# A change to a kernel

A Trainium2 kernel in raw Bass. Each change is traced through the code before it is run; then its result is given, and at the end why.

## The inputs

From the reference program:

~~~python
D_MODEL = 2048
BATCH = 1
SEQ = 256
DEPTH = 2
HEAD_DIM = 128
N_HEADS = D_MODEL // HEAD_DIM
A_Q_HEADS = N_HEADS // 2
A_KV_HEADS = A_Q_HEADS // 4
A_HALF_WINDOW = 128
B_HEADS = N_HEADS - A_Q_HEADS
B_CONFIGS = ((128, 1), (512, 4), (2048, 16))
C_HEADS = N_HEADS
GRID_W = 64
NA_KH = 8
NA_KW = 16
RMS_EPS = 1e-5
NEG = -1e30
A_Q_COLS = A_Q_HEADS * HEAD_DIM
A_KV_COLS = A_KV_HEADS * HEAD_DIM
B_COLS = B_HEADS * HEAD_DIM
AB_WIDTH = A_Q_COLS + B_COLS
AB_SPLITS = (A_Q_COLS,
             A_Q_COLS + A_KV_COLS,
             A_Q_COLS + 2 * A_KV_COLS,
             A_Q_COLS + 2 * A_KV_COLS + B_COLS,
             A_Q_COLS + 2 * A_KV_COLS + 2 * B_COLS,
             A_Q_COLS + 2 * A_KV_COLS + 3 * B_COLS)
AB_IN_COLS = A_Q_COLS + 2 * A_KV_COLS + 3 * B_COLS + AB_WIDTH
C_WIDTH = C_HEADS * HEAD_DIM
C_IN_COLS = 4 * C_WIDTH
DEPTH_2 = 1
POOL_WINDOWS = (2, 4, 8, 16)
POOL_GROUPS = 4
POOL_GROUP_DIM = D_MODEL // 16
GDN_HEAD_DIM = 128
GDN_CONV = 4
def setup_inputs(seed=0):
    out = dict(first_inputs(seed))
    for name, value in second_inputs(seed + 1).items():
        if name != "x":
            out[name + "_2"] = value
    return out
def setup_inputs(seed=0):
    import zlib
    import numpy as np
    out = dict(_drawn_inputs(seed))
    spreads = {}
    factors = {'ln_ab': 7.675,
     'sink_a': 4.877,
     'ln_c': 8.0,
     'rpb_c': 4.262,
     'norm1_w_2': 3.823,
     'pool_b_2': 64.0,
     'gdn_norm_w_2': 23.605,
     'lru_conv_b_2': 10.573,
     'lru_ba_2': 200.0,
     'lru_bx_2': 198.16,
     'norm2_w_2': 12.386,
     'final_norm_w_2': 22.687,
     'pool_scale_2': 7.782}
    for name, (base, spread) in spreads.items():
        noise = np.random.default_rng([zlib.crc32(name.encode()), seed]).standard_normal(out[name].shape)
        drawn = base * np.exp(spread * noise) if base else spread * noise
        out[name] = __import__('jax').numpy.asarray(drawn.astype(out[name].dtype))
    for name, factor in factors.items():
        out[name] = (out[name] * factor).astype(out[name].dtype)
    return out
~~~

## The kernel

This version passes the check below. Parts that the changes do not touch are left out, as marked.

~~~python
from contextlib import ExitStack
import concourse.bass as bass
from concourse import mybir
F32, FR = mybir.dt.float32, mybir.dt.float32r
ALU, ACT, AX_X = mybir.AluOpType, mybir.ActivationFunctionType, mybir.AxisListType.X
P = 128
S = 256
D = 2048
NT = S // P
NK = D // P
PANEL = 512
QK = 4
# ... lines 13 to 20 left out
GDN_H = 6
# ... lines 22 to 24 left out
N_AB, N_OUT, N_C, N_IN2, N_FFN = 13, 4, 16, 10, 12
# ... lines 26 to 30 left out
AT_OUT2 = AT_IN2 + N_IN2
# ... lines 32 to 44 left out
LOW_FFN = LOW_IN2 + N_IN2
# ... lines 46 to 65 left out
    def link(self, ins):
        self.then(ins)
        self.wait()
def program(nc, a):
    ctx = ExitStack()
    with ctx:
# ... lines 72 to 98 left out
        aux = ctx.enter_context(nc.psum_tensor("aux", [P, 4, PANEL], F32))
# ... lines 100 to 129 left out
        conv_begun, conv_done, silu_done = sem("conv_begun"), sem("conv_done"), sem("silu_done")
# ... lines 131 to 136 left out
        sq_ready, ss_ready, ss_eps, ss_root, beta_ready = (
            sem(n) for n in ("sq_ready", "ss_ready", "ss_eps", "ss_root", "beta_ready"))
        gv_turned, gv_ready = sem("gv_turned"), sem("gv_ready")
        decay_in, decay_cum, decay_arg, decay_exp, gram_ready, gram_masked = (
            sem(n) for n in ("decay_in", "decay_cum", "decay_arg", "decay_exp", "gram_ready", "gram_masked"))
# ... lines 142 to 172 left out
        from_columns = lambda v: v.rearrange("p a (c r) -> p a r c", r=GRID_H)
        in_rows = lambda v: v.rearrange("p a (r c) -> p a r c", r=GRID_H)
        ss, var, std, rstd = small[:, 0:2], small[:, 2:4], small[:, 4:6], small[:, 6:8]
        parts = gates[:, 156:164].rearrange("p (t i) -> p t i", t=NT)
        parts_f = gates[:, 164:172].rearrange("p (t i) -> p t i", t=NT)
        ss_f, two_var, two_std, two_rstd = small[:, 20:22], small[:, 8:12], small[:, 12:16], small[:, 16:20]
        mx = lambda b: small[:, 8 + 8 * b:10 + 8 * b]
        nm = lambda b: small[:, 10 + 8 * b:12 + 8 * b]
        rs = lambda b: small[:, 12 + 8 * b:14 + 8 * b]
        es = lambda b: small[:, 14 + 8 * b:16 + 8 * b]
        den = lambda b: small[:, 24 + 4 * b:26 + 4 * b]
        rden = lambda b: small[:, 26 + 4 * b:28 + 4 * b]
        xt = proj[:, 48:64, :]
        lnf = proj[:, 48:56, :].rearrange("p a s -> p (a s)")
        final_gain = work[:, 16:24, :].rearrange("p a s -> p (a s)")
        by_token = lambda v: v.rearrange("p (t a) s -> p t (a s)", t=NT)
        x_f = by_token(proj[:, 0:16, :])
        late = lambda m: ff_x[:, 4 * m:4 * m + 4, :, :].rearrange("p k a s -> p k (a s)")
        LAST = slice((N_OUT - 1) * PANEL, N_OUT * PANEL)
        LEFT, PIECES = slice(0, 768), (slice(768, 1408), slice(1408, D))
        scaled_tokens = lambda n: token_scale[:].unsqueeze(1).broadcast_to([P, n, S])
        wide = lambda v: v.rearrange("p k n -> p (k n)").rearrange("p (k n) -> p k n", n=S)
        flipped = lambda p, by_token: sum(p > v for v in by_token) % 2
        ahead = lambda p, by_token: sum(p > v for v in by_token)
        by_head = lambda bank, t: acc[:, bank, t * PANEL:(t + 1) * PANEL].rearrange("p (a d) -> p a d", a=4)
        turned_v = lambda layer, n: layer == 0 and n == 0
        token_v = lambda layer, n: proj[:, value_tile(layer, n), :].rearrange("p (k d) -> p k d", k=NT)
        halves = lambda h: acc[:, h, :].rearrange("p (j a s) -> p j a s", j=2, a=2)
        tiles = lambda first, n: proj[:, first:first + n, :]
        blocks = lambda first, n: proj[:, first:first + n // 2, :].rearrange("p a (b s) -> p (a b) s", b=2)
        wblocks = lambda first, n: work[:, first:first + n // 2, :].rearrange("p a (b s) -> p (a b) s", b=2)
        consts = wblocks(20, 16)
        const = lambda i: consts[:, i, :]
        lru_w = wblocks(6, 12)
        counts = work[:, 12:16, :]
        pool_a, pool_b = work[:, 16:20, :], work[:, 0:3, :]
        gate_w = small[:, 64:256]
        flat_proj = proj[:].rearrange("p a s -> p (a s)")
        first_gain = flat_proj[:, 48 * S - NK:48 * S]
        gw_hi, gw_lo = ff_hi[:, 0, 0:192], ff_hi[:, 1, 0:192]
        gates_t = work[0:12, 5, :]
        inv_norm = lambda x: small[:, 8 + 8 * x:16 + 8 * x]
        eps = small[:, 62:63]
        by_head_tile = lambda v: v.rearrange("p (h t) -> p t h", t=NT)
        inv_q, inv_k = small[:, 8:20], by_head_tile(small[:, 20:32])
        go_norm, inv_q2 = small[:, 64:76], small[:, 76:88]
        decay_rows = lambda h: wblocks(26 + h % 2, 2)
        a_log, dt_bias, exp_a_log, c_neg, c_pos = (small[:, 32 + 6 * i:38 + 6 * i] for i in range(5))
        by_tile = lambda v: v.rearrange("p (t h) -> p t h", t=NT)
        g_x, g_u, g_w, g_eq, g_q, g_rc = (gates[:, 18 * i:18 * i + 18] for i in range(6))
        g_log, g_beta, g_cum, g_ncum = (by_tile(gates[:, 108 + 12 * i:120 + 12 * i]) for i in range(4))
        g_rest, g_nbeta = gates[:, 18:24], by_tile(gates[:, 36:48])
        g_beta1, g_beta2 = by_tile(gates[:, 54:66]), by_tile(gates[:, 66:78])
        bV = blocks(SPARE0, 12)
        gB, gX, gXT = blocks(Q0, 12), blocks(K0, 12), blocks(V0, 12)
# ... lines 228 to 233 stand in the diff
        half_bank = lambda g: (aux[:, 3, :] if g == 2 else acc_bank(2 + g)).rearrange("p (a b) -> p a b", a=4)
        upper, lower = slice(0, P // 2), slice(P // 2, P)
        x_bank = lambda g: acc_bank(0) if g == 0 else aux[:, 3, :]
        v_bank = lambda g: acc_bank((1, 0, 2)[g])
        def row_of(vector, n):
            return bass.AP(tensor=vector.tensor, offset=0, ap=[[0, P], [1, n]])
        block = ctx.enter_context(nc.Block())
        def paired(eng, n, body, straight=1):
            for i in range(straight):
                body(i, i % 2)
            pairs = (n - straight) // 2
            if pairs:
                with eng.Fori(0, pairs) as r:
                    body(2 * r + straight, straight % 2)
                    body(2 * r + (straight + 1), straight % 2 ^ 1)
            if n % 2 == 0:
                body(n - 1, 1)
        @block.sync
        def _(sp):
            def load(gp, dst, src, chunks=range(4)):
                for c in chunks:
                    sp.wait_ge(lo_ready, 4 * gp - 3 + c)
                    sp.dma_start(dst(c), src(c)).then_inc(raw_landed[c], 16)
            def up_piece(w, col):
                return lambda c: w[c % 2 * (D // 2):(c % 2 + 1) * (D // 2), bass.ds(col + c // 2 * S, S)
                                   ].rearrange("(k p) n -> p k n", p=P)
            def load_up(gp, w, col):
                load(gp, lambda c: wide(raw[:, c]), up_piece(w, col))
            def load_down(gp, w, col, row0=0, chunks=range(4)):
                load(gp, lambda c: raw[:, c], lambda c: w[bass.ds(row0 + c * 512, 512), bass.ds(col, PANEL)
                                                         ].rearrange("(k p) n -> p k n", p=P), chunks)
            def outs(w, gp0):
                with sp.Fori(0, N_OUT) as q:
                    load_down(q + gp0, w, q * PANEL)
            x_rows = a["x"].rearrange("(t p) d -> p t d", p=P)
            def load_x(i):
                cols = slice(i * PANEL, (i + 1) * PANEL)
                sp.dma_start(resid[:, :, cols], x_rows[:, :, cols]).then_inc(x_landed[i], 16)
            def load_middle():
                for out, src in (
                        (work[:, 20:26, :], a["mid_consts"]),
                        (consts[:, M_POOLW:M_POOLW + POOL_G, :], a["pool_w_2"].rearrange("g c d -> c g d")),
                        (lru_w[:, 0:LRU_B, :], a["lru_wa_2"].rearrange("g c d -> c g d")),
                        (lru_w[:, LRU_B:2 * LRU_B, :], a["lru_wx_2"].rearrange("g c d -> c g d")),
                        (counts, a["counts"])):
                    sp.dma_start(out, src).then_inc(mid_landed, 16)
            def load_small():
                for out, src in (
                        (gate_w.rearrange("p (k n) -> p k n", k=NK),
                         a["w_in_2"][:, IN2_GATES:IN2_GATES + 12].rearrange("(k p) n -> p k n", p=P)),
                        (a_log, row_of(a["gdn_a_log_2"], GDN_H)),
                        (dt_bias, row_of(a["gdn_dt_bias_2"], GDN_H))):
                    sp.dma_start(out, src).then_inc(mid_landed, 16)
            def load_first(c, k0, n, landed):
                row = c * 512 + k0 * P
# ... lines 289 to 316 left out
            for p, (col, _) in enumerate(AB_PANELS):
# ... lines 318 to 320 left out
                elif p > 1:
# ... lines 322 to 362 left out
        def _(act):
            chain = Chain(act, act_chain)
            copy = lambda out, in_, **k: nc.scalar.activation(out, in_, ACT.Copy, **k)
            def split(gp, c, first=False):
                act.wait_ge(raw_landed[c], 16 * gp + 16)
                if not first:
# ... lines 369 to 387 left out
            def out_panel(gp, between=None, last=False, begun=False):
                for c in range(4):
# ... lines 390 to 392 left out
                    elif not last:
# ... lines 394 to 495 left out
            def high(layer, j):
# ... lines 497 to 501 left out
            def finish(layer, gp):
                def between(c):
# ... lines 504 to 507 left out
                    elif c == 1:
                        silu(1)
                        silu(2)
                        high(layer, 0)
                    else:
                        high(layer, c - 1)
# ... lines 514 to 517 left out
                high(layer, 3)
            def mixers(p, c):
# ... lines 520 to 566 left out
                if at in (23, 28, 32, 36):
# ... lines 568 to 570 left out
                    f(q, q, ACT.Silu).then_inc(silu_done, 1)
                    if x < 3:
                        act.wait_ge(silu_done, x + 1)
# ... lines 574 to 576 left out
                if 6 <= p < 9 and c == 3:
                    act.wait_ge(ss_eps, p - 5)
                    f(inv_norm(p - 6), inv_norm(p - 6), ACT.Sqrt).then_inc(ss_root, 1)
                if p >= 7 and c == 1:
                    act.wait_ge(decay_arg, p - 6)
                    for h in (2 * (p - 7), 2 * (p - 7) + 1):
                        D_ = gram(h)
# ... lines 584 to 586 left out
                        for t in range(NT):
                            ins = f(gB[:, 2 * h + t, :], gB[:, 2 * h + t, :], ACT.Exp, bias=g_cum[:, t, h:h + 1])
                    ins.then_inc(decay_exp, 1)
            def middle():
# ... lines 591 to 593 left out
                f(tiles(CONV0 + 16, 2), tiles(CONV0 + 16, 2), ACT.Silu).then_inc(silu_done, 1)
# ... lines 595 to 597 left out
                copy(act_hi[:, POOL_G + GDN_H:NK, :], tiles(XR0, LRU_B)).then_inc(mid_hi, 1)
# ... lines 599 to 608 left out
                def first_product(r, g):
                    act.wait_ge(w1_ready, 3 * r + g + 1)
                    copy(gW1[:, 4 * g:4 * g + 4, :], bank4(aux[:, g, :])).then_inc(w1_out, 1)
                turned_inverse(0)
                beta_values(0)
                first_product(0, 0)
# ... lines 615 to 617 left out
                first_product(0, 1)
                first_product(0, 2)
                beta_values(2)
                act.wait_ge(evacuated, 2 * AT_OUT2)
                f(tiles(Z0, GDN_H), tiles(Z0, GDN_H), ACT.Silu).then_inc(silu_done, 1)
                with act.Fori(1, 5) as r:
                    for g in range(3):
                        first_product(r, g)
# ... lines 626 to 723 left out
            def last_of_x(c):
# ... lines 725 to 727 left out
                elif c == 3:
# ... lines 729 to 767 left out
            for p in range(N_IN2):
                panel(AT_IN2 + p, tile_pair(4 * IN2_PANELS[p]), lambda c: mixers(p, c), late=p == 0)
            middle()
# ... lines 771 to 774 left out
        def _(dve):
# ... lines 776 to 778 left out
            stt = nc.vector.scalar_tensor_tensor
# ... lines 780 to 798 left out
            def out_panel(gp, out, between=None, last=False, begun=False, before=None):
                for c in range(4):
# ... lines 801 to 808 left out
                    elif not last:
# ... lines 810 to 864 left out
            def two_norms(k):
# ... lines 866 to 871 left out
                stt(two_var[:, 2:4], ss_f, 1.0 / D, var, ALU.mult, ALU.add).then_inc(var_ready, 1)
# ... lines 873 to 875 left out
            def low_of_x(k, i, gain, x_hi, x_lo):
                dve.wait_ge(hi_act, 4 * k + i + 1)
                for j in range(4):
# ... lines 879 to 883 left out
                    ins = stt(out, x, params[:, gain + kb:gain + kb + 1], hi, ALU.mult, ALU.subtract)
# ... lines 885 to 896 left out
            def bias_and_max(layer, n, b):
# ... lines 898 to 909 left out
                stt(scores, s, SCALE, bias_, ALU.mult, ALU.add).then_inc(biased, 1)
# ... lines 911 to 939 left out
                            out_out(layer, n + b - 2)
                def before(c):
                    if c % 2 == 1:
                        normalise(layer, n + c // 2, c // 2)
                return {"between": between, "before": before}
            def gate(layer, j):
                dve.wait_ge(z_ready, 4 * layer + j + 1)
                if j == HEADS // 4 - 1:
                    dve.wait_ge(o_out, HEADS * (layer + 1))
                y = proj[:, 4 * j:4 * j + 4, :]
                tt(y, y, proj[:, Z_TILE + 4 * j:Z_TILE + 4 * j + 4, :], ALU.mult).then_inc(gated, 1)
            def low(layer, j):
                dve.wait_ge(y_hi, 4 * layer + j + 1)
                four = slice(4 * j, 4 * j + 4)
                out, y, hi = ff_lo[:, four, :], proj[:, four, :], ff_hi[:, four, :].bitcast(F32)
                if layer == 1:
                    out, y, hi = in_rows(out), from_columns(y), in_rows(hi)
                tt(out, y, hi, ALU.subtract).then_inc(y_lo, 1)
            def finish(layer, gp, n):
                def between(c):
                    if c == 0:
                        out_out(layer, HEADS - 2)
                        dve.wait_ge(o_out, HEADS * layer + 12)
                        gate(layer, 0)
                    elif c == 1:
                        gate(layer, 1)
                        low(layer, 0)
                    elif c == 2:
                        out_out(layer, HEADS - 1)
                        gate(layer, 2)
                        low(layer, 1)
                    else:
                        low(layer, 2)
                panel(gp, lambda h: to_tile(Z_TILE + 12, h, n), between)
                gate(layer, 3)
                low(layer, 3)
            def conv_rows(outs, ins_, taps, biases, n_taps, begun=0):
                for j in range(begun, n_taps):
                    for out, x, tap, bias_ in zip(outs, ins_, taps, biases):
                        w = tap(n_taps - 1 - j)
                        if j == 0 and bias_ is not None:
                            ins = ts(out, x, w, bias_, ALU.mult, ALU.add)
                        elif j == 0:
                            ins = ts(out, x, w, None, ALU.mult)
                        else:
                            ins = stt(out[:, j:S], x[:, 0:S - j], w, out[:, j:S], ALU.mult, ALU.add)
                    if j < n_taps - 1:
                        chain.link(ins)
                return ins
            def conv_lru(b):
                conv_rows([proj[:, SPARE0 + b, :]], [proj[:, XR0 + b, :]],
                          [lambda j: params[:, PR_LRU_CONV + 6 * j + b:PR_LRU_CONV + 6 * j + b + 1]],
                          [params[:, PR_LRU_CB + b:PR_LRU_CB + b + 1]], 4).then_inc(conv_done, 1)
            def conv_qkv(n):
                dve.wait_ge(conv_begun, n + 1)
# ... lines 995 to 1000 stand in the diff
                if c == 0 and p > 0:
                    dve.wait_ge(evacuated, 2 * (AT_IN2 + p))
                if (p, c) == (0, 0):
                    for t in range(NT):
                        ins = ts(resid[:, t, :], x_f[:, t, :], two_rstd[:, t:t + 1], None, ALU.mult)
                    ins.then_inc(resid_normed, 1)
                    dve.wait_ge(resid_normed, 1)
                if (p, c) == (0, 1):
                    dve.wait_ge(gw_high, 1)
                    tt(gw_lo, gate_w, gw_hi.bitcast(F32), ALU.subtract).then_inc(gw_low, 1)
                if (p, c) == (1, 1):
                    dve.wait_ge(gates_turned, 1)
                    ab = aux[:, 0, 2 * P:2 * P + 24].rearrange("p (t n) -> p t n", t=NT)
                    for t in range(NT):
                        stt(g_x[:, 6 * t:6 * t + 6], ab[:, t, 0:6], two_rstd[:, 2 + t:3 + t], dt_bias, ALU.mult, ALU.add)
                    chain.link(ts(g_x[:, 12:18], params[:, PR_LAM:PR_LAM + LRU_B], -1.0, None, ALU.mult))
                    chain.link(stt(g_eq, g_x, -1.0, g_x, ALU.mult, ALU.max))
                    ts(g_u, g_eq, -1.0, None, ALU.mult).then_inc(gates_x, 1)
                if (p, c) == (1, 2):
                    dve.wait_ge(gates_exp, 1)
                    chain.link(ts(g_w, g_u, 1.0, None, ALU.add))
                    chain.link(ts(g_eq, g_w, 1.0, None, ALU.is_equal))
                    stt(g_rc, g_w, -1.0, g_eq, ALU.add, ALU.add).then_inc(gates_w, 1)
                    dve.wait_ge(gates_w, 1)
                    chain.link(nc.vector.reciprocal(g_rc, g_rc))
                if (p, c) == (1, 3):
                    dve.wait_ge(gates_ln, 1)
                    chain.link(tt(g_q, g_q, g_u, ALU.mult))
                    tt(g_eq, g_eq, g_u, ALU.mult)
                    chain.link(tt(g_q, g_q, g_rc, ALU.mult))
                    chain.link(tt(g_q, g_q, g_eq, ALU.add))
                    chain.link(stt(g_x, g_x, 0.0, g_q, ALU.max, ALU.add))
                    for t in range(NT):
                        ins = stt(g_log[:, t, :], g_x[:, 6 * t:6 * t + 6], -1.0, exp_a_log, ALU.mult, ALU.mult)
                    ins.then_inc(gates_g, 1)
                    ts(c_neg, g_x[:, 12:18], -8.0, None, ALU.mult)
                    ts(c_pos, g_x[:, 12:18], 8.0, None, ALU.mult)
                if (p, c) == (2, 2):
                    dve.wait_ge(gates_cum, 1)
                    nc.vector.tensor_copy(g_cum, by_tile(aux[:, 0, 64:76]))
                    ts(g_ncum, by_tile(aux[:, 0, 64:76]), -1.0, None, ALU.mult)
                    nc.vector.tensor_copy(g_rest, aux[:, 0, 80:86]).then_inc(gates_ready, 1)
                if (p, c) == (2, 1):
                    dve.wait_ge(pool_mm, 1)
                    for g in range(POOL_G):
                        ins = ts(proj[:, U0 + g, :], aux[:, 2 + g // 2, (g % 2) * S:(g % 2 + 1) * S],
                                 params[:, PR_PB + g:PR_PB + g + 1], params[:, PR_PS + g:PR_PS + g + 1],
                                 ALU.add, ALU.mult)
                    ins.then_inc(pool_y, 1)
                if 8 <= at < 8 + LRU_B:
                    conv_lru(at - 8)
                if (p, c) == (4, 2):
                    dve.wait_ge(lru_ab, 1)
                    chain.link(tt(m2, lru_a, lru_a, ALU.mult))
                    stt(m2, m2, 1.0, work[:, 0:LRU_B, :], ALU.add, ALU.mult).then_inc(lru_m2, 1)
                if (p, c) == (4, 3):
                    chain.link(tt(i_in, i_in, xc, ALU.mult))
                if (p, c) == (5, 0):
                    dve.wait_ge(lru_mult, 1)
                    chain.link(nc.vector.memset(m2[:, :, 0:1], 1.0))
                    chain.link(tt(i_in, i_in, m2, ALU.mult))
                if (p, c) == (5, 1):
                    for b in range(LRU_B):
                        ins = nc.vector.tensor_tensor_scan(proj[:, SPARE0 + b, :], lru_a[:, b, :], i_in[:, b, :],
                                                           0.0, ALU.mult, ALU.add)
                    chain.link(ins)
                if (p, c) == (5, 3):
                    dve.wait_ge(lru_gelu, 1)
                    tt(m2, xc, gr, ALU.mult).then_inc(lru_y, 1)
                if p >= 7 and c == 0:
                    dve.wait_ge(decay_cum, p - 6)
                    for h in (2 * (p - 7), 2 * (p - 7) + 1):
                        cum = lambda t: aux[:, 0, (h % 2) * S + t * P:(h % 2) * S + (t + 1) * P]
                        tt(gram(h)[:, 0, :], cum(0), const(M_T), ALU.add)
                        tt(gram(h)[:, 2, :], cum(1), const(M_T), ALU.add)
                        for t in range(NT):
                            ins = stt(gB[:, 2 * h + t, :], cum(t), -1.0, const(M_NAT), ALU.mult, ALU.add)
                    ins.then_inc(decay_arg, 1)
                if 6 <= p < 9 and c == 1:
                    if p == 6:
                        dve.wait_ge(pool_mm, 1)
                    else:
                        dve.wait_ge(decay_cum, p - 6)
                    for h in (2 * (p - 6), 2 * (p - 6) + 1):
                        for t in range(NT):
                            ins = ts(decay_rows(h)[:, t, :], const(M_LE), g_log[:, t, h:h + 1], None, ALU.mult)
                    ins.then_inc(decay_in, 1)
                if 6 <= p < 9 and c == 3:
                    x = p - 6
                    dve.wait_ge(ss_ready, x + 1)
                    ts(inv_norm(x), aux[:, 1, 8 * x:8 * x + 8], 1e-6, None, ALU.add).then_inc(ss_eps, 1)
                if p >= 7 and c == 1:
                    x = p - 7
                    dve.wait_ge(ss_root, x + 1)
                    chain.link(nc.vector.reciprocal(inv_norm(x), inv_norm(x)))
                    if x == 1:
                        chain.link(ts(inv_q, inv_q, SCALE, None, ALU.mult))
                        chain.link(tt(inv_q2, inv_q, inv_q, ALU.mult))
                        chain.link(ts(inv_q2, inv_q2, 1.0 / P, None, ALU.mult))
                    if x == 2:
                        chain.link(tt(g_beta1, g_beta, inv_k, ALU.mult))
                        chain.link(tt(g_beta2, g_beta1, inv_k, ALU.mult))
                        ts(g_nbeta, g_beta2, -1.0, None, ALU.mult).then_inc(beta_ready, 1)
                if 20 <= at < 38 and at != 23:
# ... lines 1105 to 1122 stand in the diff
                def first_inverse(g):
                    dve.wait_ge(level_first, g + 1)
# ... lines 1125 to 1132 stand in the diff
                first_inverse(1)
                dve.wait_ge(gram_masked, GDN_H)
                mask(2, M_LEVEL, level_first)
                dve.wait_ge(x_init, 2)
                mask(1, M_LEVEL + 1, by_vector)
                first_inverse(2)
                dve.wait_ge(x_init, 3)
                mask(2, M_LEVEL + 1, by_vector)
                dve.wait_ge(w_used, 4 * AT_OUT2)
                to_tile(4 * IN2_PANELS[N_IN2 - 1], 1, LOW_IN2 + N_IN2 - 1)
                split(AT_OUT2, 1)
                def better(r, last=False, amid=None):
                    for g in range(3):
                        dve.wait_ge(z_ready_inv, 3 * r + g + 1)
                        tt(four(gXT, g), four(gXT, g), bank4(aux[:, g, :]), ALU.subtract).then_inc(x_next, 1)
                    if amid:
                        amid()
                    for g in range(3):
                        dve.wait_ge(x_back_mm, 3 * r + g + 1)
                        if last:
                            nc.vector.tensor_copy(gX[upper, 4 * g:4 * g + 4, upper], half_bank(g)[upper, :, upper]
                                                  ).then_inc(x_back, 1)
                        else:
                            nc.vector.tensor_copy(four(gX, g), bank4(acc_bank(g))).then_inc(x_back, 1)
                def low_of(y, first, n):
                    tt(act_lo[:, first:first + n, :], y, act_hi[:, first:first + n, :].bitcast(F32), ALU.subtract
                       ).then_inc(mid_split, 1)
                dve.wait_ge(mid_hi, 1)
                better(0, amid=lambda: low_of(tiles(U0, POOL_G), 0, POOL_G))
                better(1, amid=lambda: low_of(tiles(XR0, LRU_B), POOL_G + GDN_H, LRU_B))
                with dve.Fori(2, 4) as r:
                    better(r)
                better(4, last=True)
                for g in range(3):
                    dve.wait_ge(z_ready_inv, 3 * 5 + g + 1)
                    corner = gXT[upper, 4 * g:4 * g + 4, lower]
                    tt(corner, corner, bank4(aux[:, g, :])[upper, :, lower], ALU.subtract).then_inc(x_next, 1)
                heads = lambda v, t: v[:, t * GDN_H:(t + 1) * GDN_H, :]
                six = lambda v: v[:, 0:GDN_H * P].rearrange("p (a b) -> p a b", a=GDN_H)
                dve.wait_ge(u_mm, 1)
                nc.vector.tensor_copy(heads(gU, 0), six(u_bank)).then_inc(u_out, 1)
                dve.wait_ge(carry_mm, 1)
                for h in range(GDN_H):
                    ins = stt(bV[:, 2 * h + 1, :], six(carry_bank)[:, h, :], g_nbeta[:, 1, h:h + 1], bV[:, 2 * h + 1, :],
                              ALU.mult, ALU.add)
                ins.then_inc(rhs_ready, 1)
                dve.wait_ge(u_mm, 2)
                nc.vector.tensor_copy(heads(gU, 1), six(u_bank)).then_inc(u_out, 1)
                split(AT_OUT2, 2)
                y = lambda j: tiles(K0 + 2 * j, 2)
                for j in range(3):
                    dve.wait_ge(go_sq, j + 1)
                    ins = nc.vector.tensor_reduce(go_norm[:, 4 * j:4 * j + 4], bank4(tiles(SQ0 + 2 * j, 2).rearrange(
                        "p a s -> p (a s)")), AX_X, ALU.add)
                chain.link(ins)
                tt(go_norm, go_norm, inv_q2, ALU.mult).then_inc(go_eps, 1)
# ... lines 1189 to 1198 left out
                dve.wait_ge(silu_done, 6)
                for j in range(3):
                    dve.wait_ge(go_turned, j + 1)
                    stt(y(j), norm_bank(j).rearrange("p (a s) -> p a s", a=2), params[:, PR_GN:PR_GN + 1],
# ... lines 1203 to 1206 left out
            def ffn():
# ... lines 1208 to 1236 left out
                def gate_panel(g, i, first=False):
                    gp = g * N_FFN + AT_FFN
                    n = 8 * g + (i + LOW_FFN)
                    def out(h):
                        if first and h == 0:
# ... lines 1242 to 1268 left out
                def ups(g, first=0):
                    with dve.Fori(first, 4) as i:
# ... lines 1271 to 1273 left out
                gate_panel(0, 0, first=True)
                ups(0, first=1)
# ... lines 1276 to 1285 left out
            def first_low(i):
                dve.wait_ge(hi_act, i + 1)
                for kb in range(4 * i, 4 * i + 4):
                    ins = stt(act_lo[:, kb, :], xt[:, kb, :], first_gain[:, kb:kb + 1],
                              act_hi[:, kb, :].bitcast(F32), ALU.mult, ALU.subtract)
                ins.then_inc(lo_act, 1)
            for k in range(QK):
                last = k == QK - 1
                dve.wait_ge(*((hi_act, 1) if last else (begun_x_hi, k + 1)))
                stt(act_lo[:, k, :], xt[:, k, :], first_gain[:, k:k + 1], act_hi[:, k, :].bitcast(F32),
# ... lines 1296 to 1353 left out
            for p in range(1, N_IN2):
                panel(AT_IN2 + p, lambda h: to_tile(4 * IN2_PANELS[p], h, LOW_IN2 + p), lambda c: mixers(p, c),
                      unfinished=p == N_IN2 - 1)
            middle()
# ... lines 1358 to 1378 left out
        def _(pool):
# ... lines 1380 to 1407 left out
            def level(g, mask):
                return tt(gBm[:, 4 * g:4 * g + 4, :], gB[:, 4 * g:4 * g + 4, :],
                          mask.unsqueeze(1).broadcast_to([P, 4, P]), mul)
            def first_level(g):
                pool.wait_ge(gram_masked, 2 * g + 2)
# ... lines 1413 to 1422 left out
            for g in range(3):
                pool.wait_ge(w1_ready, 3 * 4 + g + 1)
                tt(gBm[:, 4 * g:4 * g + 4, upper], gB[:, 4 * g:4 * g + 4, upper],
# ... lines 1426 to 1435 left out
        def _(pe):
            mm = nc.tensor.matmul
            def first_panel():
                out = lambda t: acc[:, 0, t * PANEL:(t + 1) * PANEL]
                def piece(c, ks, x_hi, x_lo, high, low):
                    x = lambda v, k, t: v[:, 4 * c + k, t * P:(t + 1) * P]
                    pe.wait_ge(*x_hi)
                    pe.wait_ge(*high)
# ... lines 1444 to 1450 left out
                    pe.wait_ge(*low)
# ... lines 1452 to 1482 left out
            def panel(gp, x, between=None, ready=None, within=None, amid=None, after_out=False, flip=0):
                for c in range(4):
# ... lines 1485 to 1488 left out
                    elif r == 0 and gp > 0:
# ... lines 1490 to 1555 left out
            def last_panel(gp):
                pe.wait_ge(evacuated, 2 * gp - 2)
                for t in range(NT):
                    out = acc[:, 1, t * PANEL:(t + 1) * PANEL]
                    for c in range(4):
# ... lines 1561 to 1563 left out
                        high, low = (late(2 * c), late(2 * c + 1)) if c < 2 else (w_hi[:, c - 2], w_lo[:, c - 2])
                        for k in range(QK):
                            x = lambda v: v[:, 4 * c + k, t * P:(t + 1) * P]
                            mm(out, x(act_hi), high[:, k, :], start=(c == 0 and k == 0), stop=False)
                            mm(out, x(act_hi), low[:, k, :], start=False, stop=False)
                            ins = mm(out, x(act_lo), high[:, k, :], start=False, stop=(c == 3 and k == QK - 1))
# ... lines 1570 to 1673 left out
            def finish(layer):
                def between(c):
# ... lines 1676 to 1678 left out
                    elif c == 2:
# ... lines 1680 to 1708 left out
            def mixers(p, c):
                if (p, c) == (0, 3):
                    pe.wait_ge(gw_low, 1)
                    for k in range(NK):
                        w_h, w_l = gw_hi[:, 12 * k:12 * k + 12], gw_lo[:, 12 * k:12 * k + 12]
                        mm(aux[0:12, 0, 0:S], w_h, act_hi[:, k, :], start=(k == 0), stop=False)
                        mm(aux[0:12, 0, 0:S], w_h, act_lo[:, k, :], start=False, stop=False)
                        ins = mm(aux[0:12, 0, 0:S], w_l, act_hi[:, k, :], start=False, stop=(k == NK - 1))
                    ins.then_inc(gates_mm, 1)
                if (p, c) == (1, 0):
                    pe.wait_ge(gates_out, 1)
                    for t in range(NT):
                        ins = nc.tensor.transpose(aux[:, 0, S + 12 * t:S + 12 * t + 12],
                                                  gates_t[:, t * P:(t + 1) * P], ident[0:12, 0:12])
                    ins.then_inc(gates_turned, 1)
                if (p, c) == (2, 1):
                    pe.wait_ge(gates_g, 1)
                    mm(aux[:, 0, 64:76], const(M_LE), gates[:, 108:120], start=True, stop=True)
                    mm(aux[:, 0, 80:86], const(M_GT), gates[:, 108:114], start=True, stop=True
                       ).then_inc(gates_cum, 1)
                if (p, c) == (2, 0):
                    pe.wait_ge(pool_d, 1)
                    for g, d in enumerate((pool_a[:, 0, :], pool_b[:, 0, :], pool_a[:, 2, :], pool_b[:, 2, :])):
                        ins = mm(aux[:, 2 + g // 2, (g % 2) * S:(g % 2 + 1) * S], const(M_POOLW + g), d,
                                 start=True, stop=True)
                    ins.then_inc(pool_mm, 1)
                b = 4 * p + c - 10
                if 0 <= b < LRU_B:
                    pe.wait_ge(conv_done, b + 1)
                    if b == 1:
                        pe.wait_ge(pool_y, 1)
                    if b >= 2:
                        pe.wait_ge(lru_sig, b - 1)
                    bank = aux[:, 1 + b % 2, :]
                    mm(bank[:, 0:S], lru_w[:, b, :], proj[:, SPARE0 + b, :], start=True, stop=True)
                    mm(bank[:, S:2 * S], lru_w[:, LRU_B + b, :], proj[:, SPARE0 + b, :], start=True, stop=True
                       ).then_inc(lru_pre, 1)
                if 6 <= p < 9 and c == 2:
                    x = p - 6
                    pe.wait_ge(sq_ready, x + 1)
                    if x == 0:
                        pe.wait_ge(lru_sig, LRU_B)
                    else:
                        pe.wait_ge(ss_eps, x)
                    for i in range(8):
                        ins = mm(aux[:, 1, 8 * x + i:8 * x + i + 1], work[:, 12 + i // 2, (i % 2) * P:(i % 2 + 1) * P],
                                 const(M_ONES)[:, 0:1], start=True, stop=True)
                    ins.then_inc(ss_ready, 1)
                if 6 <= p < 9 and c == 3:
                    pe.wait_ge(decay_in, p - 5)
                    if p == 6:
                        pe.wait_ge(gates_ready, 1)
                    else:
                        pe.wait_ge(decay_exp, p - 6)
                    for i in range(4):
# ... lines 1764 to 1783 stand in the diff
                        ins = nc.tensor.transpose(x_bank(g)[:, i * P:(i + 1) * P], gX[:, 4 * g + i, :], ident[:])
                    ins.then_inc(x_turned, 1)
                def turn_values(g):
                    for m in range(4 * g, 4 * g + 4):
                        ins = nc.tensor.transpose(v_bank(g)[:, (m % 4) * P:(m % 4 + 1) * P],
                                                  proj[:, CONV0 + 12 + m // 2, (m % 2) * P:(m % 2 + 1) * P], ident[:])
                    ins.then_inc(gv_turned, 1)
                def first_product(g):
                    for i in range(4):
                        ins = mm(aux[:, g, i * P:(i + 1) * P], gBm[:, 4 * g + i, :], gXT[:, 4 * g + i, :],
                                 start=True, stop=True)
                    ins.then_inc(w1_ready, 1)
                pe.wait_ge(evacuated, 2 * AT_OUT2 - 1)
                turn_inverse(0)
                pe.wait_ge(silu_done, 4)
                turn_values(0)
                pe.wait_ge(x_copied, 1)
                pe.wait_ge(level_masked, 1)
                pe.wait_ge(gram_masked, GDN_H)
                first_product(0)
                turn_inverse(1)
                turn_values(1)
                pe.wait_ge(x_copied, 2)
                turn_inverse(2)
                pe.wait_ge(by_vector, 1)
                first_product(1)
                pe.wait_ge(x_copied, 3)
                pe.wait_ge(by_vector, 2)
                first_product(2)
                pe.wait_ge(silu_done, 5)
                pe.wait_ge(evacuated, 2 * AT_OUT2)
                turn_values(2)
                def better(r, first=False):
                    for g in () if first else range(3):
                        pe.wait_ge(level_masked, 3 * r + g - 1)
                        pe.wait_ge(x_next, 3 * r + g - 2)
                        first_product(g)
                    for g in () if first else range(3):
                        for i in range(4):
                            ins = nc.tensor.transpose(acc_bank(g)[:, i * P:(i + 1) * P], gXT[:, 4 * g + i, :], ident[:])
                        ins.then_inc(x_back_mm, 1)
                    for g in range(3):
                        pe.wait_ge(w1_out, 3 * r + g + 1)
                        if not first:
                            pe.wait_ge(x_back, 3 * r + g - 2)
                        for i in range(4):
                            m = 4 * g + i
                            ins = mm(aux[:, g, i * P:(i + 1) * P], gX[:, m, :], gW1[:, m, :], start=True, stop=True)
                        ins.then_inc(z_ready_inv, 1)
                def last_better():
                    for g in range(3):
                        pe.wait_ge(level_masked, 3 * 5 + g - 1)
                        pe.wait_ge(x_next, 3 * 5 + g - 2)
                        for i in range(4):
                            m = 4 * g + i
                            ins = mm(aux[upper, g, i * P + P // 2:(i + 1) * P], gBm[:, m, upper], gXT[:, m, lower],
                                     start=True, stop=True)
                        ins.then_inc(w1_ready, 1)
                        for i in range(4):
                            ins = nc.tensor.transpose(half_bank(g)[upper, i, upper], gXT[upper, 4 * g + i, upper],
                                                      ident[upper, upper])
                        ins.then_inc(x_back_mm, 1)
                    for g in range(3):
                        pe.wait_ge(w1_out, 3 * 5 + g + 1)
                        pe.wait_ge(x_back, 3 * 5 + g - 2)
                        for i in range(4):
                            m = 4 * g + i
                            ins = mm(aux[upper, g, i * P + P // 2:(i + 1) * P], gX[upper, m, upper], gW1[upper, m, lower],
                                     start=True, stop=True)
                        ins.then_inc(z_ready_inv, 1)
                better(0, first=True)
                pe.wait_ge(gv_ready, 3)
                with pe.Fori(1, 5) as r:
                    better(r)
                last_better()
                out_part(0, 0)
                out_part(0, 1)
                pe.wait_ge(x_next, 3 * 6)
                for h in range(GDN_H):
# ... lines 1863 to 1866 left out
                for h in range(GDN_H):
                    ins = mm(carry_bank[:, h * P:(h + 1) * P], gram(h)[:, 3, :], gU[:, h, :], start=True, stop=True)
# ... lines 1869 to 1872 left out
                for h in range(GDN_H):
# ... lines 1874 to 1878 left out
                for h in range(GDN_H):
                    out = lambda t: aux[:, h // 2, (h % 2) * S + t * P:(h % 2) * S + (t + 1) * P]
                    mm(out(0), gram(h)[:, 0, :], gU[:, h, :], start=True, stop=True)
                    mm(out(1), gram(h)[:, 1, :], gU[:, h, :], start=True, stop=False)
                    ins = mm(out(1), gram(h)[:, 2, :], gU[:, GDN_H + h, :], start=False, stop=True)
# ... lines 1884 to 1903 left out
            for p in range(1, N_IN2):
                panel(AT_IN2 + p, act_x, lambda c: mixers(p, c))
            middle()
# ... lines 1907 to 1984 left out
~~~

## The check

Each version is built for the chip and then run in the instruction-level simulator with its race detector on. The run must end, and the outputs must be finite and agree with the reference within bounds. A version can fail by a data race, a semaphore race, a deadlock, NaN or inf, wrong values, a read of memory that it has not written, or a refusal by the build. The simulator fills memory that was never written with NaN and refuses most reads of bytes that still belong to an earlier tile.

## Change 1, to the kernel above

~~~diff
--- before.py
+++ after.py
@@ -228,6 +228,7 @@
         gU = blocks(CONV0 + 12, 12)
         gBm, gW1 = blocks(CONV0, 12), blocks(GR0, 12)
         gram = lambda h: wblocks(2 * h, 4)
+        gram_low = lambda h: aux[:, 1, h % 2 * S:(h % 2 + 1) * S] if h < 4 else aux[:, h % 2, S:2 * S]
         u_bank, carry_bank = acc[:, 1, :], aux[:, 0:2, :].rearrange("p b n -> p (b n)")
         norm_bank = lambda j: aux[:, 3, :] if j == 2 else acc[:, 1, j * PANEL:(j + 1) * PANEL]
         acc_bank = lambda i: acc[:, i // 2, (i % 2) * PANEL:(i % 2 + 1) * PANEL]
@@ -995,6 +996,15 @@
                 conv_rows([proj[:, CONV0 + n, :]], [proj[:, Q0 + n, :]],
                           [lambda j: params[:, PR_GDN_CONV + 18 * j + n:PR_GDN_CONV + 18 * j + n + 1]],
                           [None], 4, begun=1).then_inc(conv_done, 1)
+            def masked_gram(h):
+                dve.wait_ge(gram_ready, h + 1)
+                dots = aux[:, 2 + h % 2, :].rearrange("p (a b) -> p a b", a=4)
+                chain.link(tt(gram(h)[:, 3, :], dots[:, 3, :], gram(h)[:, 1, :], ALU.mult))
+                tt(gram(h)[:, 0:3, :], dots[:, 0:3, :], gram(h)[:, 0:3, :], ALU.mult)
+                for t in range(NT):
+                    ins = stt(gB[:, 2 * h + t, :], gram_low(h)[:, t * P:(t + 1) * P],
+                              g_beta2[:, t, h:h + 1], gB[:, 2 * h + t, :], ALU.mult, ALU.mult)
+                ins.then_inc(gram_masked, 1)
             def mixers(p, c):
                 lru_a, m2, i_in, xc, gr = (tiles(t0, LRU_B) for t0 in (CONV0 + 12, XR0, CONV0 + 6, SPARE0, GR0))
                 at = 4 * p + c
@@ -1105,18 +1115,13 @@
                     conv_qkv(at - 20)
                 if at == 22:
                     conv_qkv(3)
+                if p == N_IN2 - 1 and c in (1, 2):
+                    dve.wait_ge(decay_exp, c)
+                    masked_gram(2 * c - 2)
+                    masked_gram(2 * c - 1)
             def middle():
                 four = lambda v, g: v[:, 4 * g:4 * g + 4, :]
                 bank4 = lambda v: v.rearrange("p (a b) -> p a b", a=4)
-                def masked_gram(h):
-                    dve.wait_ge(gram_ready, h + 1)
-                    dots = aux[:, 2 + h % 2, :].rearrange("p (a b) -> p a b", a=4)
-                    chain.link(tt(gram(h)[:, 3, :], dots[:, 3, :], gram(h)[:, 1, :], ALU.mult))
-                    tt(gram(h)[:, 0:3, :], dots[:, 0:3, :], gram(h)[:, 0:3, :], ALU.mult)
-                    for t in range(NT):
-                        ins = stt(gB[:, 2 * h + t, :], aux[:, h % 2, S + t * P:S + (t + 1) * P],
-                                  g_beta2[:, t, h:h + 1], gB[:, 2 * h + t, :], ALU.mult, ALU.mult)
-                    ins.then_inc(gram_masked, 1)
                 def mask(g, level, done):
                     tt(four(gBm, g), four(gB, g), const(level).unsqueeze(1).broadcast_to([P, 4, P]), ALU.mult
                        ).then_inc(done, 1)
@@ -1125,8 +1130,6 @@
                     tt(four(gX, g), ident[:].unsqueeze(1).broadcast_to([P, 4, P]), four(gBm, g), ALU.subtract
                        ).then_inc(x_init, 1)
                 dve.wait_ge(decay_exp, 3)
-                for h in range(4):
-                    masked_gram(h)
                 first_inverse(0)
                 masked_gram(4)
                 masked_gram(5)
@@ -1764,20 +1767,32 @@
                         ins = mm(aux[:, 0, i * P:(i + 1) * P], const(M_ONES), decay_rows(i // 2)[:, i % 2, :],
                                  start=True, stop=True)
                     ins.then_inc(decay_cum, 1)
-            def middle():
-                pe.wait_ge(silu_done, 3)
-                pe.wait_ge(decay_exp, 3)
-                for h in range(GDN_H):
+                if p == N_IN2 - 1 and c in (1, 2):
+                    if c == 1:
+                        pe.wait_ge(silu_done, 3)
+                        pe.wait_ge(ss_eps, 3)
+                    grams(2 * c - 2)
+            def grams(first):
+                for h in (first, first + 1):
                     q, k = proj[:, CONV0 + h, :], proj[:, CONV0 + 6 + h, :]
-                    if h >= 2:
+                    if h == 2:
+                        pe.wait_ge(gram_masked, 2)
+                    elif h >= 4:
                         pe.wait_ge(gram_masked, h - 1)
-                    low, high = aux[:, h % 2, :], aux[:, 2 + h % 2, :]
+                    low, high = gram_low(h), aux[:, 2 + h % 2, :]
                     for t in range(NT):
                         kt = k[:, t * P:(t + 1) * P]
-                        mm(low[:, S + t * P:S + (t + 1) * P], kt, kt, start=True, stop=True)
+                        mm(low[:, t * P:(t + 1) * P], kt, kt, start=True, stop=True)
                     mm(high[:, 0:S], k[:, 0:P], q, start=True, stop=True)
                     mm(high[:, S:S + P], k[:, P:S], q[:, P:S], start=True, stop=True)
-                    mm(high[:, S + P:2 * S], k[:, 0:P], k[:, P:S], start=True, stop=True).then_inc(gram_ready, 1)
+                    ins = mm(high[:, S + P:2 * S], k[:, 0:P], k[:, P:S], start=True, stop=True)
+                    if h >= 4:
+                        ins.then_inc(gram_ready, 1)
+                    elif h % 2 == 1:
+                        ins.then_inc(gram_ready, 2)
+            def middle():
+                pe.wait_ge(decay_exp, 3)
+                grams(4)
                 def turn_inverse(g):
                     pe.wait_ge(x_init, g + 1)
                     for i in range(4):
~~~

### Trace

1. Hunks in order.
   - Hunk 1 adds `gram_low(h)`. Heads 0 to 3 use `aux` bank 1, half `h % 2`; head 4 uses bank 0 upper half; head 5 uses bank 1 upper half.
   - Hunk 2 puts `masked_gram` ahead of the Vector `mixers`, reading `gram_low(h)`.
   - Hunk 3 calls it for heads 0,1 at (p,c)=(9,1) and 2,3 at (9,2), after `decay_exp` 1 and 2, and drops the old definition from `middle`.
   - Hunk 4 drops the loop over four heads from the Vector `middle`.
   - Hunk 5 adds `grams(first)` on TensorE, called at (9,1) and (9,2), then `grams(4)` in `middle`. The waits on `gram_masked` and the increments of `gram_ready` change.

2. Are the Gram operands ready at (9,1)? Heads read `proj[CONV0+h]` and `proj[CONV0+6+h]`, tiles 0 to 11. The Vector engine runs `conv_qkv(at - 20)` with tile 3 at 22, so tiles 0 to 3 are done before 23, 0 to 11 by step 31, and 0 to 15 by 35. The Silu steps are 23, 28, 32 and 36. The third is therefore able to cover tiles 0 to 11. The later `pe.wait_ge(silu_done, 4)` before value tiles 12 to 15 agrees, and `middle` does tiles 16 and 17 for count 5. `silu_done` 3 is kept ahead of `grams(0)`, and `grams(2)` follows it on the same queue. Closed.

3. What lies in bank 1? The norm sums write `aux[:, 1, 8*x:...]` at p=6,7,8. Their reader is `ts(inv_norm(x), aux[:, 1, ...]).then_inc(ss_eps, 1)`. `pe.wait_ge(ss_eps, 3)` covers all three. The recurrence matmuls used banks 1 and 2 earlier, and TensorE passed `lru_sig` LRU_B at p=6. Banks 2 and 3 held the pool products, whose reader finished at `pool_y`, awaited at b=1. Closed for all three banks among the printed users.

4. What lies in bank 0? `decay_cum` 3 is written at (8,3) and read on the Vector engine at (9,0), possibly by ScalarE at (9,1) too (its lines are partly left out). Early heads never use bank 0: `gram_low` is bank 1 and `high` is bank 2 or 3. `grams(4)` still follows `pe.wait_ge(decay_exp, 3)`. This is why the new lambda moves heads 0 and 2 off bank 0.

5. Collisions between TensorE and the Vector engine. The Trainium skill's PSUM page guards by bank and quadrant, not by address, so heads 0 and 1 sharing bank 1 is the sharp case. By hand:
   - Heads 0,1: head 0 has no increment; head 1's last matmul adds 2. The Vector engine waits for `gram_ready` 1, and the value goes 0 to 2, so reading bank 1 starts only after both heads' matmuls. MATMULs complete in program order by the TensorE page, so head 0 is covered.
   - Heads 2,3: `h == 2` waits for `gram_masked` 2, so both reads of banks 1, 2, 3 are over. Head 3 needs no further wait. Its increment takes the value to 4, and the read of head 2 waits for 3.
   - Head 4: waits for `gram_masked` 3, writes banks 0 and 2. Head 3's reads use banks 1 and 3. No shared bank.
   - Head 5: waits for `gram_masked` 4, writes banks 1 and 3. Head 4's reads use banks 0 and 2. No shared bank.
   Every output has `start=True, stop=True`, so clearing the written-bits of the whole bank harms no open sum, and data are kept.

6. The increments. Total of `gram_ready` is 2+2+1+1 = 6, matching `gram_ready, h + 1` up to 6. Can one wait be met by different increments? Only TensorE increments, and the 2-to-4 step follows `gram_masked` 2, which the Vector engine sends after its wait on 2. Ordered. Is an increment of 2 legal on a compute instruction? The Trainium skill's key constraints say compute semaphores go by 1. Every compute increment printed elsewhere is 1. The `then_inc` call takes an amount and no printed rule or message shows the builder refusing 2; this stays as an open risk, not a finding.

7. Vector inputs at (9,1). `g_beta2` is written in the `x == 2` branch of `p >= 7 and c == 1`, earlier in the same call, and closed by `chain.link(tt(g_beta2, ...))`. `masked_gram` then reads it. The `ts(g_nbeta...)` writes another slice. The exponentials: ScalarE at p=7 does heads 0,1 and signals `decay_exp` 1; p=8 does 2,3 and signals 2. `decay_exp, c` gives 1 and 2, exactly the pairs used. `stt` has one PSUM tensor input, with `gB` in SBUF. Each `tt` has one PSUM input as well. Legal.

8. Does early masking overwrite something still live? `gram(h)` is work tiles 2h and 2h+1, so heads 0 to 3 write tiles 0 to 7; the norm squares are work 12 to 15. ScalarE at (9,1) handles `gram(4)` and `gram(5)`, tiles 8 to 11. `gB` for heads 0 to 3 is `Q0` to `Q0+3`, already replaced before the exponentials. The last convolutions, n=16 and 17, read `Q0+16` and `Q0+17`. Inside the function, reading `gram(h)[:, 1, :]` is linked before the write to `0:3`. Closed.

9. GpSimd can now start `first_level(0)` sooner, since its wait is `gram_masked, 2 * g + 2`. It writes `gBm[0:4]`, tiles `CONV0` and `CONV0+1`, which are q0 and q1. TensorE read both before `gram_ready` 2, and `gram_masked` 2 follows that. For g=1 the tiles are q2 and q3, with `gram_masked` 4 after head 3. Keys at `CONV0+6` on are untouched, and q4, q5 wait for 6. The norm squares were taken from q earlier, with `sq_ready` 3 passed by TensorE at (8,2). Closed.

10. Could it hang? Earlier exchanges have the Vector engine waiting a chunk later than TensorE: `pool_mm` (2,0) to (2,1), `ss_ready` (p,2) to (p,3), `decay_cum` (p,3) to (p+1,0). The new one is in the same chunk: Vector (9,1) waits for TensorE (9,1). If the Vector engine ran `mixers` ahead of splitting chunk 1, and TensorE ran its part after chunk 1's matmuls, both would wait for ever. The Vector panel body is left out. What is printed is that the helpers have two separate hooks, `before` and `between`, and `mixers` goes in the `between` place. That suggests the split of chunk c precedes it, which leaves chunk 1's matmuls free to run. TensorE (9,2) then waits for `gram_masked` 2 from Vector (9,1), which needs nothing of chunk 2. ScalarE (9,1) needs `decay_arg` 3 from Vector (9,0), after `decay_cum` 3. No cycle among the printed edges.

11. Removed waits. TensorE `middle` lost `silu_done` 3, moved to (9,1). Its `decay_exp` 3 stays. The Vector `middle` keeps `decay_exp` 3 before `first_inverse(0)`; the inverse needs `gB` of heads 0,1, now masked earlier on the same queue, and its wait on `level_first` comes from GpSimd after `gram_masked` 2. `chain` use is moved within one queue outside any loop, so its count remains consistent.

12. Weighing. No printed access is unordered. The riskiest is head 1's write beside head 0's read in bank 1, closed by the single `ins.then_inc(gram_ready, 2)`. What remains is the same-chunk wait, dependent on an unprinted panel body, and the increment of 2. The forecast is that the version passes, with a hang as the foremost alternative.

Verdict before the run: it passes the check (chance of passing: 82 in 100).

### Result

The version passed the check. It also gave the right result on a Trainium2 chip.

## Why change 1 passed

A near version failed with a data race:

~~~text
PsumBankConflict: PSUM bank conflict (core 0): DVE READ(aux) and the earlier PE WRITE(aux) both use PSUM bank 5, partitions 0-31, and nothing orders them: the earlier instruction is PE instruction #5955 and engine DVE is only synchronized with PE instructions through #5953.
Prior Instruction I-12684 :  PE Matmult out=[dt.float32@aux_set+896:[[2048, 128], [1, 128]]] in=[dt.float32@proj_set+12160:[[16384, 128], [1, 128]], dt.float32@proj_set+12160:[[16384, 128], [1, 128]]] start_tensor_calc=True stop_tensor_calc=True tile_size=(128, 128) tile_position=(0, 0) 
[cut]
~~~

From that version to this one (the hunks that bear on the fault; one other is left out):

~~~diff
--- before.py
+++ after.py
@@ -229,4 +229,5 @@
         gBm, gW1 = blocks(CONV0, 12), blocks(GR0, 12)
         gram = lambda h: wblocks(2 * h, 4)
+        gram_low = lambda h: aux[:, 1, h % 2 * S:(h % 2 + 1) * S] if h < 4 else aux[:, h % 2, S:2 * S]
         u_bank, carry_bank = acc[:, 1, :], aux[:, 0:2, :].rearrange("p b n -> p (b n)")
         norm_bank = lambda j: aux[:, 3, :] if j == 2 else acc[:, 1, j * PANEL:(j + 1) * PANEL]
@@ -1002,5 +1003,5 @@
                 tt(gram(h)[:, 0:3, :], dots[:, 0:3, :], gram(h)[:, 0:3, :], ALU.mult)
                 for t in range(NT):
-                    ins = stt(gB[:, 2 * h + t, :], aux[:, 1, h % 2 * S + t * P:h % 2 * S + (t + 1) * P],
+                    ins = stt(gB[:, 2 * h + t, :], gram_low(h)[:, t * P:(t + 1) * P],
                               g_beta2[:, t, h:h + 1], gB[:, 2 * h + t, :], ALU.mult, ALU.mult)
                 ins.then_inc(gram_masked, 1)
@@ -1775,7 +1776,9 @@
                 for h in (first, first + 1):
                     q, k = proj[:, CONV0 + h, :], proj[:, CONV0 + 6 + h, :]
-                    if h >= 2:
+                    if h == 2:
+                        pe.wait_ge(gram_masked, 2)
+                    elif h >= 4:
                         pe.wait_ge(gram_masked, h - 1)
-                    low, high = aux[:, 1, h % 2 * S:(h % 2 + 1) * S], aux[:, 2 + h % 2, :]
+                    low, high = gram_low(h), aux[:, 2 + h % 2, :]
                     for t in range(NT):
                         kt = k[:, t * P:(t + 1) * P]
@@ -1783,6 +1786,11 @@
                     mm(high[:, 0:S], k[:, 0:P], q, start=True, stop=True)
                     mm(high[:, S:S + P], k[:, P:S], q[:, P:S], start=True, stop=True)
-                    mm(high[:, S + P:2 * S], k[:, 0:P], k[:, P:S], start=True, stop=True).then_inc(gram_ready, 1)
+                    ins = mm(high[:, S + P:2 * S], k[:, 0:P], k[:, P:S], start=True, stop=True)
+                    if h >= 4:
+                        ins.then_inc(gram_ready, 1)
+                    elif h % 2 == 1:
+                        ins.then_inc(gram_ready, 2)
             def middle():
+                pe.wait_ge(decay_exp, 3)
                 grams(4)
                 def turn_inverse(g):
~~~

It could most easily have broken in `aux` bank 1, which heads 0 and 1 share at (9,1). Head 0 now signals nothing. Head 1's last matmul does `ins.then_inc(gram_ready, 2)`, so the Vector engine's wait for 1 passes only after both heads are written. MATMULs complete in program order (the TensorE page). `pe.wait_ge(gram_masked, 2)` then protects the reads of heads 0 and 1, and heads 2 and 3 repeat the scheme up to 4. Heads 4 and 5 alternate banks 0 and 1, waiting for `gram_masked` 3 and 4.

The near version put every head's `low` in `aux[:, 1, ...]` and signalled after each head. Its message names a write at `aux_set+896`. That is 512 + 384, the upper half of bank 1 with t=1, so an odd head. The Vector engine was synchronized only through #5953, and the write is #5955. Likely it was reading the preceding even head's half; the message does not print that read or the head number. Disjoint columns do not help. The rule, from the PSUM page and matched by the message, is bank and quadrant rather than address.

The trace in hindsight. Right, and by the real cause: step 5 decided it, with bank 1 shared and one increment of 2 after head 1. The result settles two open doubts: the increment of 2 in step 6 built and ran, and the same-chunk wait in step 10 did not hang. Step 10 rested on the unprinted Vector panel body, and step 11's source of `level_first` for group 0 on left-out GpSimd lines. The trace did not follow head 4's read of bank 0 against `first_product(0)`; `pe.wait_ge(gram_masked, GDN_H)` stands before it.

To carry over. To carry over: when two products are packed into halves of one PSUM bank, check that each read waits for every earlier write to the bank and that each next write waits for every earlier read, not merely that the columns are disjoint.
